# Modulated transformer block with differential attention, recurrence, Fourier mixing and gated MLP

A Trainium2 kernel in Tile, and a series of changes to it. Each change is traced through the code, then its result is given.

The kernel normalises and modulates 1152 tokens, runs Fourier, recurrent and two-softmax attention branches, projects their mix, and finishes with a gated MLP; many float32 products are made from a high and a low part by the three matmuls of `mm3`. The MLP runs in two passes, of five and then four token tiles, each over 22 hidden groups, and a group takes seven products on PE whose results ACT, DVE and POOL combine in `after` into `hid[g]`. The low half of `hid[g]` is a deferred call kept in `late`, and down-projection work waits in `units_q` until its due product and the running `credit` let it go. Between the passes a loop drains part of that queue while the generator `start_pass_b` builds `AV[1]`, and the same generator later writes the first five output tiles. Tile derives the semaphores from tile accesses and hands out slots by tag, so the order in which the Python code traces writes and reads decides what a reader sees.

## The inputs

The reference program's inputs, by name, type and shape:

~~~text
x_prompt: float32 [1, 128, 1024]
x_sample: float32 [1, 1024, 1024]
cache_k: float32 [1, 1, 128, 4, 2, 64]
cache_v: float32 [1, 1, 128, 4, 128]
state_lru: float32 [1, 1, 2, 256]
c: float32 [1, 1024]
c_ctx: float32 [1024]
w_mod: float32 [1, 1024, 6144]
b_mod: float32 [1, 6144]
g_pre_mix: float32 [1, 1024]
g_post_mix: float32 [1, 1024]
g_pre_ffn: float32 [1, 1024]
g_post_ffn: float32 [1, 1024]
w_in: float32 [1, 1024, 2304]
w_out: float32 [1, 1024, 1024]
w_lambda: float32 [1, 4, 64]
g_subln: float32 [1, 128]
conv_w: float32 [1, 4, 256]
conv_b: float32 [1, 256]
lru_wa: float32 [1, 2, 4, 64, 64]
lru_ba: float32 [1, 2, 256]
lru_wx: float32 [1, 2, 4, 64, 64]
lru_bx: float32 [1, 2, 256]
lru_lambda: float32 [1, 2, 256]
w_gate_up: float32 [1, 1024, 5632]
w_down: float32 [1, 2816, 1024]
~~~

## The kernel

This version passes the check below. Parts that the changes do not touch are left out, as marked.

~~~python
import math
from collections import deque
import numpy as np
import concourse.bass as bass
import concourse.tile as tile
from concourse import mybir
F32 = mybir.dt.float32
F32R = mybir.dt.float32r
AF = mybir.ActivationFunctionType
OP = mybir.AluOpType
AX = mybir.AxisListType
PSUM = bass.MemoryType.PSUM
P = 128
D = 1024
NL = 1024
NP = 128
T = NL + NP
NT = T // P
KT = D // P
CW = 384
NCH = T // CW
HID = 2816
NJ = HID // P
NH = 4
EPS = 1e-6
LI = 0.8 - 0.6 * math.exp(-0.3 * 0)
RG_C = 8.0
GAP = 3
TL = NL + GAP + NP
LCH = TL // 3
UNITS = [("xf", 0, 0), ("xf", 1, 0), ("k", 0, 0), ("k", 0, 1), ("k", 1, 0), ("k", 1, 1),
         ("q", 0, 0), ("q", 0, 1), ("xr", 0, 0), ("gr", 0, 0), ("xr", 1, 0), ("gr", 1, 0),
         ("q", 1, 0), ("q", 1, 1)]
_BASE = {"xr": 1536, "gr": 1792, "xf": 2048}
NU = len(UNITS)
_V = {}
# ... lines 37 to 42 left out
NV = _o
def _tables():
# ... lines 45 to 69 left out
    ang = np.tile(ang, (4, 1))
# ... lines 71 to 120 left out
_OUTS = {"y": (T, D), "new_k": (P, 512), "new_v": (P, 512), "new_h": (2, 256)}
def _body(tc, nc, A):
    PE, ACT, DVE, POOL, SP = nc.tensor, nc.scalar, nc.vector, nc.gpsimd, nc.sync
    def pool(name, bufs=1, side="left", space=None, **kw):
        if space is not None:
            kw["space"] = space
        return tc.alloc_tile_pool(name=name, bufs=bufs, side=side, **kw)
    def rdma(eng, out, in_):
        f = lambda v: v.bitcast(F32) if v.dtype == F32R else v
        eng.dma_start(f(out), f(in_))
    def copy(eng, out, in_):
        if eng is ACT:
            ACT.activation(out, in_, AF.Copy)
        else:
            eng.tensor_copy(out, in_)
    def lo(out, x, hi, eng=DVE):
        eng.tensor_tensor(out, x, hi.bitcast(F32), op=OP.subtract)
    def rstd(out, ssq, n, eps_ap=None):
        POOL.tensor_scalar(out, ssq, 1.0 / n, EPS if eps_ap is None else eps_ap,
                           op0=OP.mult, op1=OP.add)
        POOL.tensor_tensor(out, out, mhalf[:, :out.shape[1]], op=OP.pow)
    def mm3(out, wh, wl, xh, xl, first, last):
        PE.matmul(out, wh, xl, start=first, stop=False)
        PE.matmul(out, wh, xh, start=False, stop=False)
        PE.matmul(out, wl, xh, start=False, stop=last)
    QH = tc.dram_tile([512, T], F32, name="QH")
    QL = tc.dram_tile([512, T], F32, name="QL")
    KH = tc.dram_tile([512, T], F32, name="KH")
    KL = tc.dram_tile([512, T], F32, name="KL")
    VS = tc.dram_tile([T, 512], F32, name="VS")
    MH = tc.dram_tile([D, T], F32, name="MH")
    ML = tc.dram_tile([D, T], F32, name="ML")
    X1 = tc.dram_tile([T, D], F32, name="X1")
    FS = tc.dram_tile([5, P, D], F32, name="FS")
    H2B = tc.dram_tile([4, P, D], F32, name="H2B")
    GR = tc.dram_tile([2, 16, P], F32, name="GR")
    cp = pool("const")
    vec = cp.tile([P, NV], F32, name="vec")
    ident = cp.tile([P, P], F32, name="ident")
    mhalf = cp.tile([P, 16], F32, name="mhalf")
    M = cp.tile([P, 2, 48], F32, name="M")
    S1 = cp.tile([P, 2, KT], F32, name="S1")
    S2 = cp.tile([P, 2, KT], F32, name="S2")
    nlam = cp.tile([P, 1], F32, name="nlam")
    gsub = cp.tile([P, 1], F32, name="gsub")
    cm = cp.tile([P, KT, 32], F32, name="cm")
    V = {k: vec[:, s:e] for k, (s, e) in _V.items()}
    hp = pool("h")
    hh = hp.tile([P, KT, T], F32R, name="hh")
    hl = hp.tile([P, KT, T], F32R, name="hl")
# ... lines 171 to 173 left out
    xft = [fw.tile([P, T], F32, name=f"xft{u}") for u in range(2)]
    mm = pool("mm", bufs=2, space=PSUM)
    ax = pool("aux", bufs=1, space=PSUM, side="right")
    def aux(name, tag):
        return ax.tile([P, 512], F32, name=name, tag="aux" + tag)
    raws, wsl, xts, xch, xT = {}, {}, {}, {}, {}
    def load_x(t):
        n, i = divmod(t, 3)
        if i == 0:
            xch[n] = st.tile([P, 3, D], F32, name=f"x{n}", tag="x", bufs=4)
        xts[t] = xch[n][:, i]
        SP.dma_start(xts[t], A["x"][t * P:(t + 1) * P])
    def load_raw(i):
        raws[i] = wp.tile([P, D], F32, name=f"raw{i}", tag="raw", bufs=2)
        SP.dma_start(raws[i], A["w_in_u"][i])
    def split_w(i):
        w = wp.tile([P, 2, KT, P], F32R, name=f"w{i}", tag="w", bufs=4)
        r = raws.pop(i).rearrange("p (k c) -> p k c", c=P)
        copy(ACT, w[:, 0], r)
        lo(w[:, 1], r, w[:, 0])
        wsl[i] = w
    def mod_mm(bank, w, k):
        n = w.shape[1] // 4
        for j in range(4):
            PE.matmul(bank[32 * j:32 * j + 32, :n], cm[:, k], w[:, n * j:n * j + n],
                      start=(k == 0), stop=(k == KT - 1), tile_position=(0, 32 * j))
    def mod_rows(bank, pl, name, w):
        rows = pl.tile([P, 512], F32, name=f"rows{name}", tag="rows", bufs=1)
        copy(DVE, rows[:, :w], bank[:, :w])
        return rows
    def mod_cols(rows, name, c0, w, tag):
        nb = w // P
        bt = aux(f"modt{name}", tag)
        for b in range(nb):
            PE.transpose(bt[:, b * P:(b + 1) * P], rows[:, b * P:(b + 1) * P], ident)
        bv = bt[:, :nb * P].rearrange("p (b j q) -> p j b q", b=nb, q=32)
        cs = slice(c0 // P, c0 // P + 4 * nb)
        bm = V["b_mod"][:, cs].rearrange("p (j b) -> p j b", b=nb)
        for r in range(2):
            DVE.tensor_tensor(M[:, r, cs].rearrange("p (j b) -> p j b", b=nb),
                              bv[:, :, :, r], bm, op=OP.add)
    LD, LM = 3, 1
# ... lines 216 to 221 left out
    def load_wm0(s):
        for q in range(4):
            t = wm[s, q] = st.tile([P, 2, 2, 256], F32, name=f"wm{s}{q}", tag="wm", bufs=6)
            SP.dma_start(t.rearrange("p k g c -> p (k g c)"),
                         A["w_mod0"][s, :, D * q:D * (q + 1)])
# ... lines 227 to 235 left out
    ssx = st.tile([P, NT], F32, name="ssx")
    rsx = st.tile([P, NT], F32, name="rsx")
    junk = hh[:, KT - 1, 0:D]
    def norm_x(t):
        c = slice(t, t + 1)
        ACT.activation(junk, xts[t], AF.Square, accum_out=ssx[:, c])
        rstd(rsx[:, c], ssx[:, c], D)
        DVE.tensor_scalar(xts[t], xts[t], rsx[:, c], None, op0=OP.mult)
    def turn_x(n, k0, k1, eng):
        b = mm.tile([P, 3, 512], F32, name=f"tp{n}{k0}", tag="mm")
        for i in range(3):
            for k in range(k0, k1):
                PE.transpose(b[:, k - k0, i * P:(i + 1) * P],
                             xts[3 * n + i][:, k * P:(k + 1) * P], ident)
        if k0 == 0:
            xT[n] = st.tile([P, KT, CW], F32, name=f"xT{n}", tag="x", bufs=4)
        copy(eng, xT[n][:, k0:k1], b[:, :k1 - k0, :CW])
    def modulate(n, k):
        u = st.tile([P, CW], F32, name=f"u{n}_{k}", tag="u", bufs=3)
        c0 = n * CW
        for a, b, r in ([(0, CW, 0)] if n < 2 else [(0, 256, 0), (256, CW, 1)]):
            s, h = S1[:, r, k:k + 1], M[:, r, k:k + 1]
            x = xT[n][:, k, a:b]
            ACT.activation(hh[:, k, c0 + a:c0 + b], x, AF.Identity, scale=s, bias=h)
            DVE.tensor_scalar(u[:, a:b], x, s, h, op0=OP.mult, op1=OP.add)
        lo(hl[:, k, c0:c0 + CW], u, hh[:, k, c0:c0 + CW], POOL if (n + 2 * k) % 6 == 1 else DVE)
    rows0 = {}
    def mod0_mm(s):
        bank = aux(f"mod0{s}", "a")
        for k in range(KT):
            w = wm.pop((s, k // 2)) if k % 2 else wm[s, k // 2]
            for j in range(4):
                PE.matmul(bank[32 * j:32 * j + 32, :P], cm[:, k],
                          w[:, k % 2, j // 2, (j % 2) * P:(j % 2) * P + P],
                          start=(k == 0), stop=(k == KT - 1), tile_position=(0, 32 * j))
        rows0[s] = st.tile([P, P], F32, name=f"rows0{s}", tag="rows", bufs=1)
        copy(DVE, rows0[s], bank[:, :P])
    def mod0_cols(s):
        bt = aux(f"modt0{s}", "b")
        PE.transpose(bt[:, :P], rows0.pop(s), ident)
        ks = slice(2 * s, 2 * s + 2)
        v = lambda x: x.rearrange("p (g k) -> p g k", g=2)[:, :, ks]
        bv = bt[:, :P].rearrange("p (g j q) -> p g j q", g=2, j=2)
        for r in range(2):
            DVE.tensor_tensor(v(M[:, r, 0:16]), bv[:, :, :, r], v(V["b_mod"][:, 0:16]), op=OP.add)
            DVE.scalar_tensor_tensor(S1[:, r, ks], M[:, r, 8 + 2 * s:10 + 2 * s], 1.0,
                                     V["g_pre_mix"][:, ks], op0=OP.add, op1=OP.mult)
# ... lines 283 to 302 left out
    psu = [mm.tile([P, 3, 512], F32, name=f"pu{u}", tag="mm") for u in range(2)]
# ... lines 304 to 321 left out
    wl = st.tile([P, 4, 64], F32, name="wl")
# ... lines 323 to 325 left out
    pr = st.tile([P, 2, 64], F32, name="pr")
    for i in range(2):
        DVE.tensor_tensor(pr[:, i], wl[:, 2 * i], wl[:, 2 * i + 1], op=OP.mult)
    dt = st.tile([P, 2], F32, name="dt")
# ... lines 330 to 334 left out
    def mod_gen(mb):
        w = {}
        def load(i):
            s, k = divmod(i, KT)
            w[i] = mb.tile([P, D], F32, name=f"wmb{i}", tag="wmb", bufs=3)
            SP.dma_start(w[i], A["w_mod1"][k * P:(k + 1) * P, s * D:(s + 1) * D])
# ... lines 341 to 360 left out
        gt = mb.tile([P, 2, 2, KT], F32, name="gt")
# ... lines 362 to 368 left out
        gs = mb.tile([32, P], F32, name="gs")
# ... lines 370 to 372 left out
    HT = T // 2
    def store_mix(stage, k, src, parts=3):
        w = T // parts
        for q in range(parts):
            c = slice(q * w, (q + 1) * w)
            mh = stage.tile([P, w], F32R, name=f"mh{k}{q}", tag="mh", bufs=1)
            ml = stage.tile([P, w], F32R, name=f"ml{k}{q}", tag="ml", bufs=1)
# ... lines 380 to 387 left out
    def fft_gen(f):
        ld = {}
        for n, shp in (("dft_g", [P, 2, P]), ("dft_p", [P, 2, P]),
                       ("alt_row", [1, 512]), ("alt_col", [P, 2])):
            ld[n] = f.tile(shp, F32, name=n)
# ... lines 393 to 395 left out
        def load_dl(i):
            dl[i] = f.tile([P, 512], F32, name=f"dl{i}", tag="dl", bufs=4)
            SP.dma_start(dl[i], A["dft_l"][:, i % 8 // 4, i % 4])
# ... lines 399 to 402 left out
        g = f.tile([P, 2, 4, 256], F32, name="fg")
        gx = f.tile([1, 2, P], F32, name="gx")
        gp = f.tile([P, 2, 2, P], F32, name="gp")
        for u in range(2):
            x = xft[u]
            rev = x[:, 1023:512:-1]
            for i, op in ((0, OP.add), (1, OP.subtract)):
                e = f.tile([P, 512], F32, name=f"fe{u}{i}", tag="fe", bufs=2)
# ... lines 411 to 430 left out
        for u in range(2):
            us = slice(u * P, (u + 1) * P)
            yb = f.tile([P, T], F32, name=f"fy{u}", tag="fy", bufs=1)
            sb = f.tile([P, 512], F32, name=f"fsb{u}", tag="fsb", bufs=1)
# ... lines 435 to 462 left out
    WAITC, WAITG = 9.0, 0.8
    def lru_consts(f):
        lw = f.tile([P, 2, 2, 2, P], F32, name="lw")
        SP.dma_start(lw, A["lru_w"])
        spn = f.tile([P, 2, 4], F32, name="spn")
        tmp = f.tile([P, 4], F32, name="sptmp")
        ACT.activation(tmp, V["lam"], AF.Exp, scale=-1.0)
        ACT.activation(tmp, tmp, AF.Ln, bias=1.0)
        DVE.tensor_scalar(spn[:, 0], tmp, -RG_C, None, op0=OP.mult)
        DVE.tensor_scalar(spn[:, 1], tmp, RG_C, None, op0=OP.mult)
        nh = f.tile([P, 2, 2], F32, name="nh")
        return lw, spn, nh
    xin, ggr, lru = {}, {}, {}
    def until(*names):
        while not all(n in lru for n in names):
            yield 0.3
    def lru_gates(f, lw):
        for u in range(2):
# ... lines 481 to 484 left out
            xc = f.tile([P, TL], F32, name=f"xc{u}", tag="xc", bufs=1)
# ... lines 486 to 495 left out
            for d in range(2):
# ... lines 497 to 499 left out
                r = f.tile([P, TL], F32, name=f"r{u}{d}", tag="r", bufs=2)
                i_ = f.tile([P, TL], F32, name=f"i{u}{d}", tag="i", bufs=2)
# ... lines 502 to 510 left out
    def lru_scans(f, spn, nh, d):
        for u in range(2):
# ... lines 513 to 516 left out
            a = f.tile([P, TL], F32, name=f"a{u}{d}", tag="a", bufs=2)
            th = f.tile([P, TL], F32, name=f"th{u}{d}", tag="th", bufs=3)
# ... lines 519 to 558 left out
    def rope_gen(f, isk, u, a, b):
# ... lines 560 to 573 left out
        for p_, (m, o, op) in enumerate(((a, b, OP.subtract), (b, a, OP.add))):
            for c0, c1 in ((0, HT), (HT, T)):
                w, e = c1 - c0, min(c1, NL) - c0
                y = f.tile([P, HT], F32, name=f"ry{n}{p_}{c0}", tag="ry", bufs=1)
                z = f.tile([P, HT], F32, name=f"rz{n}{p_}{c0}", tag="rz", bufs=1)
# ... lines 579 to 585 left out
                yh = f.tile([P, HT], F32R, name=f"ryh{n}{p_}{c0}", tag="ryh", bufs=1)
                yl = f.tile([P, HT], F32R, name=f"ryl{n}{p_}{c0}", tag="ryl", bufs=1)
# ... lines 588 to 594 left out
    class Queue:
        def __init__(self, wait):
            self.wait, self.ready, self.items = wait, 0.0, deque()
        def step(self):
            while self.items:
                try:
                    return next(self.items[0]) or self.wait
                except StopIteration:
                    self.items.popleft()
            return 0.0
        def run(self, now):
            while self.items and self.ready <= now:
                self.ready = max(self.ready, now - 1.0) + self.step()
        def drain(self):
            while self.items:
                self.step()
# ... lines 611 to 613 left out
    def tick(dt):
        clock[0] += dt
        for q in (qr, qf, *ql, qm):
            q.run(clock[0])
    def drain_lru():
        while any(q.items for q in ql):
            tick(1.0)
    P_ = {}
    def evac(i, ps):
# ... lines 623 to 626 left out
        elif kind == "xr":
            if u == 0:
# ... lines 629 to 635 left out
                for v in range(2):
                    ggr[v] = rs.tile([P, T], F32, name=f"ggr{v}")
# ... lines 638 to 644 left out
            x = P_["res"].tile([P, NL + NP + 8], F32, name=f"xpad{u}", tag="xpad", bufs=1)
# ... lines 646 to 654 left out
        else:
# ... lines 656 to 658 left out
            ab = f.tile([P, T], F32, name=f"ab{i}", tag=f"ab{p}", bufs=1)
# ... lines 660 to 667 left out
    kq["rope"] = f.tile([P, 2, NL], F32, name="rope")
    SP.dma_start(kq["rope"], A["rope"])
    kq["nk"] = f.tile([P, 512], F32, name="nk")
    P_["mb"] = pool("mb", side="right")
    P_["fftw"] = pool("fftw", side="right")
    qm.items.append(mod_gen(P_["mb"]))
    qf.items.append(fft_gen(P_["fftw"]))
    vw = {}
    def load_v(half):
        hi = wp.tile([P, KT, 256], F32R, name=f"vwh{half}", tag="w", bufs=4)
        lw = wp.tile([P, KT, 256], F32R, name=f"vwl{half}", tag="w", bufs=4)
        for q in range(2):
            r = wp.tile([P, 4, 256], F32, name=f"vr{half}{q}", tag="raw", bufs=2)
            SP.dma_start(r.rearrange("p k c -> p (k c)"),
                         A["w_in_v"][half, :, q * D:(q + 1) * D])
            copy(ACT, hi[:, 4 * q:4 * q + 4], r)
            lo(lw[:, 4 * q:4 * q + 4], r, hi[:, 4 * q:4 * q + 4])
        vw[half] = (hi, lw)
    for i in range(2, NU):
        ps = mm.tile([P, 3, 512], F32, name=f"pu{i}", tag="mm")
        w = wsl.pop(i)
        for k in range(KT):
            for n in range(NCH):
# ... lines 691 to 701 left out
    def load_head(h):
        ks = kv.tile([P, 2, 1280], F32R, name=f"ks{h}", tag="ks", bufs=2)
        v = kv.tile([P, 10, P], F32, name=f"av{h}", tag="av", bufs=2)
        hs = slice(h * P, (h + 1) * P)
        for half, src in ((0, KH), (1, KL)):
            s = src[hs].rearrange("(m d) t -> d m t", m=2)
            ps_ = slice(64 * half, 64 * half + 64)
            rdma(SP, ks[ps_, :, 0:NL], s[:, :, 0:NL])
            rdma(SP, ks[ps_, :, NL + P:], s[:, :, NL:])
# ... lines 711 to 714 left out
        ck = kv.tile([P, 2, P], F32, name=f"ck{h}", tag="ck", bufs=1)
        SP.dma_start(ck, A["cache_kt"][:, 2 * h:2 * h + 2])
        heads[h] = (ks, v, ck)
    def load_q(h, c):
        q = kv.tile([P, 2, 2, CW], F32R, name=f"qs{h}{c}", tag="qs", bufs=2)
        hs = slice(h * P, (h + 1) * P)
        for half, (s0, s1) in ((0, (QH, QL)), (1, (QL, QH))):
            ps_ = slice(64 * half, 64 * half + 64)
            for st_, src in ((0, s0), (1, s1)):
                s = src[hs].rearrange("(m d) t -> d m t", m=2)
                rdma(SP, q[ps_, st_], s[:, :, c * CW:(c + 1) * CW])
        qsl[h, c] = q
    ckh = {}
    def cache_hi(h):
        ckh[h] = kv.tile([P, 2, P], F32R, name=f"ckh{h}", tag="ckh", bufs=1)
        copy(ACT, ckh[h], heads[h][2])
    def cache_lo(h):
        ks, v, ck = heads[h]
        copy(DVE, ks[0:64, :, NL:NL + P], ckh[h][0:64].bitcast(F32))
        lo(ks[64:128, :, NL:NL + P], ck[64:128], ckh[h][64:128])
    mm.release()
    vp = pool("vps", bufs=6, space=PSUM, reuse_waits="tile")
    load_v(1)
    def v_tile(half, t, b):
        cs = slice(256 * half, 256 * half + 256)
        ts_ = slice(t * P, (t + 1) * P)
        b = b[:, :256]
        for k in range(KT):
            mm3(b, hh[:, k, ts_], hl[:, k, ts_], vw[half][0][:, k], vw[half][1][:, k],
                k == 0, k == KT - 1)
            yield k
        if half:
            vs = vst[:, t % 8]
        else:
            vs = (kq["nk"][:, 256 * (t % 2):256 * (t % 2) + 256] if t % 4 > 1 else
                  wp.tile([P, D], F32, name=f"vs{t}", tag="raw", bufs=2)[:, :256])
# ... lines 751 to 754 left out
    for t in range(NT):
        for k in v_tile(0, t, vp.tile([P, 512], F32, name=f"v0{t}", tag="v")):
# ... lines 757 to 767 left out
    vst = wp.tile([P, 8, 256], F32, name="vst", tag="w", bufs=4)
    def v_second():
        for t in range(NT):
            yield from v_tile(1, t, aux(f"v1{t}", "ab"[t % 2]))
    vgen = v_second()
    def v_steps(n):
        for _ in range(n):
            next(vgen, None)
    def load_wo(k):
        wor[k] = al.tile([P, D], F32, name=f"wor{k}", tag="wor", bufs=2)
        SP.dma_start(wor[k], A["w_out"][k * P:(k + 1) * P])
    def split_wo(k, n):
        c = slice(512 * n, 512 * n + 512)
        copy(ACT, woh[:, k, c], wor[k][:, c])
    def split_wo_lo(k, n):
        c = slice(512 * n, 512 * n + 512)
        lo(wol[:, k, c], wor[k][:, c], woh[:, k, c])
    LEAD, VS1, VS2, VS3, V1, V2 = 3, 3, 2, 3, 8, 44
    units = [(h, t) for h in range(NH) for t in range(NT)]
    N = len(units)
    U = {}
    def scores(n, m, part=(0, 3)):
# ... lines 790 to 795 left out
        if part[0] == 0:
            U[n]["b", m] = sc.tile([P, 3, 512], F32, name=f"s{n}{m}", tag="s")
# ... lines 798 to 806 left out
        nm = aw.tile([P, 1], F32, name=f"nm{n}{m}", tag=f"nm{m}", bufs=2)
        DVE.tensor_reduce(nm, s, axis=AX.XY, op=OP.max, negate=True)
        U[n]["s", m] = (s, nm, nb * w)
    def expo(n, m):
        s, nm, w = U[n]["s", m]
        p = aw.tile([P, 9 * P], F32, name=f"p{n}{m}", tag=f"p{m}", bufs=2)
        ss = aw.tile([P, 1], F32, name=f"ss{n}{m}", tag=f"ss{m}", bufs=8)
        ACT.activation(p[:, :w].rearrange("p (n c) -> p n c", n=s.shape[1]), s, AF.Exp,
                       bias=nm, accum_out=ss)
        U[n]["p", m] = (p, ss)
    def coef(n):
        d = U[n]
        c = aw.tile([P, 1], F32, name=f"c{n}", tag="c", bufs=2)
        DVE.reciprocal(c, d["p", 1][1])
        DVE.scalar_tensor_tensor(c, c, nlam, d["p", 0][1], op0=OP.mult, op1=OP.mult)
        d["c"] = c
    def weights(n, eng):
        d = U[n]
        nk = 9 * P if units[n][1] < 8 else P
        w = aw.tile([P, 9 * P], F32, name=f"wt{n}", tag="wt", bufs=3)
# ... lines 827 to 829 left out
        else:
            POOL.tensor_scalar(w[:, :nk], p1, d["c"], 1.0, op0=OP.mult, op1=OP.mult)
            POOL.tensor_tensor(w[:, :nk], w[:, :nk], p0, op=OP.add)
        d["w"] = w
    def tgroup(n, g, eng, extra=None):
        d = U[n]
        b = tp.tile([P, 512], F32, name=f"t{n}{g}", tag="tp")
        kn = 3 if units[n][1] < 8 else 1
        for i in range(kn):
            PE.transpose(b[:, i * P:(i + 1) * P], d["w"][:, (3 * g + i) * P:(3 * g + i + 1) * P],
                         ident)
        if extra is not None:
            PE.transpose(b[:, CW:], U[extra]["on"], ident)
        th = aw.tile([P, CW], F32, name=f"th{n}{g}", tag="wth", bufs=6)
        copy(eng, th[:, :kn * P], b[:, :kn * P])
        d["t", g] = th
        return b
    def pv(n, g):
# ... lines 848 to 851 left out
        if g == 0:
            d["o"] = tp.tile([P, P], F32, name=f"o{n}", tag="o")
        kn, v0 = (3, 3 * g) if lat else (1, 9)
        for i in range(kn):
            PE.matmul(d["o"], d["t", g][:, i * P:(i + 1) * P], v[:, v0 + i],
                      start=(g == 0 and i == 0), stop=((g == 2 and i == 2) or not lat))
    def ocopy(n):
        o = aw.tile([P, P], F32, name=f"ob{n}", tag="ob", bufs=3)
        copy(ACT, o, U[n]["o"])
        U[n]["o"] = o
    def osquare(n):
        d = U[n]
        o = d["o"]
        jk = aw.tile([P, P], F32, name=f"jk{n}", tag="jk", bufs=1)
        so = aw.tile([P, 1], F32, name=f"so{n}", tag="so", bufs=4)
        ACT.activation(jk, o, AF.Square, accum_out=so)
        d["so"] = so
    def oscale1(n):
        d = U[n]
        e0 = aw.tile([P, 1], F32, name=f"e{n}", tag="e0", bufs=4)
        s0 = d["p", 0][1]
        POOL.tensor_scalar(e0, s0, EPS, s0, op0=OP.mult, op1=OP.mult)
        rstd(d["so"], d["so"], P, e0)
    def oscale2(n):
        d = U[n]
        on = aw.tile([P, P], F32, name=f"on{n}", tag="on", bufs=3)
        DVE.tensor_scalar(on, d["o"], d["so"], None, op0=OP.mult)
        d["on"] = on
    stg = {}
    def finish_hi(n, ps):
        h, t = units[n]
        c, i = divmod(t, 3)
        if i == 0:
            stg[h, c] = (al.tile([P, CW], F32R, name=f"mxh{n}", tag="mxh", bufs=2),
                         al.tile([P, CW], F32R, name=f"mxl{n}", tag="mxl", bufs=2))
        s = slice(i * P, (i + 1) * P)
        ACT.activation(stg[h, c][0][:, s], ps, AF.Copy, scale=gsub)
# ... lines 889 to 900 left out
    def load_mix(t, ks=((0, KT),)):
        if t not in mt:
            mt[t] = [mx.tile([P, KT, P], F32R, name=f"mt{n}{t}", tag=f"mt{n}", bufs=2)
                     for n in "hl"]
        for k0, k1 in ks:
            for dst, src in zip(mt[t], (MH, ML)):
                rdma(SP, dst[:, k0:k1], src[k0 * P:k1 * P, t * P:(t + 1) * P]
                     .rearrange("(k p) t -> p k t", p=P))
    def load_x1in(t):
        xt[t] = mx.tile([P, D], F32, name=f"x1{t}", tag="x1", bufs=2)
        SP.dma_start(xt[t], A["x"][t * P:(t + 1) * P])
    KORD = [4, 5, 6, 7, 0, 1, 2, 3]
    def grow(dst, gi, r):
        s = GR[gi, 8 * r:8 * r + 8, :]
        SP.dma_start(dst, bass.AP(tensor=s.tensor, offset=s.offset, ap=[[0, P], [1, D]]))
    def oproj_mm(t, o):
        a, b = mt.pop(t)
        for n in range(2):
            c = slice(512 * n, 512 * n + 512)
            for ki, k in enumerate(KORD):
                mm3(o[n], a[:, k], b[:, k], woh[:, k, c], wol[:, k, c], ki == 0, ki == KT - 1)
                if ki % 2:
                    yield
    def rstd2(v):
        POOL.tensor_scalar(v[:, 0:1], v[:, 0:1], v[:, 1:2], D * EPS, op0=OP.add, op1=OP.add)
        POOL.tensor_tensor(v[:, 0:1], v[:, 0:1], mhalf[:, 0:1], op=OP.pow)
    otm = {}
    def oproj_sq(t, n):
        if n == 0:
            otm[t] = mo.tile([P, 2, 512], F32, name=f"tm{t}", tag="tm", bufs=2)
        ACT.activation(otm[t][:, n], opsum[t][n], AF.Square, accum_out=ovec[:, t, n:n + 1])
    def oproj_post1(t):
        o, tm, v = opsum.pop(t), otm[t], ovec[:, t]
        x = xt[t].rearrange("p (n c) -> p n c", c=512)
        rstd2(v)
# ... lines 936 to 944 left out
    def oproj_post2(t):
        tm, v = otm[t], ovec[:, t]
        x = xt[t].rearrange("p (n c) -> p n c", c=512)
        for n in range(2):
            DVE.tensor_scalar(tm[:, n], x[:, n], v[:, 2:3], None, op0=OP.mult)
    opsum = {}
    def op_gen():
        for t in range(NT):
            if t == 0:
                load_mix(1)
                load_x1in(1)
            opsum[t] = [op[t % 2].tile([P, 512], F32, name=f"op{t}{n}", tag=f"op{n}")
                        for n in range(2)]
            for ki, _ in enumerate(oproj_mm(t, opsum[t])):
                yield t, ki
    opg = op_gen()
    def has(n):
        return 0 <= n < N
    def lat(n):
        return has(n) and units[n][1] < 8
# ... lines 965 to 971 left out
    for n in range(N + 7):
        a, t_, v, c = n, n - 3, n - 4, n - 6
        if n == LEAD:
# ... lines 975 to 979 left out
            woh = wo.tile([P, KT, D], F32R, name="woh")
            wol = wo.tile([P, KT, D], F32R, name="wol")
# ... lines 982 to 984 left out
            G1 = mx.tile([P, D], F32, name="G1")
            ovec = mx.tile([P, NT, 4], F32, name="ovec")
# ... lines 987 to 1009 left out
        on_dve = n % 3 == 0
        bt = tgroup(t_, 0, ACT, c if has(c) and not lat(t_) else None) if has(t_) else None
        if has(v - 1):
            osquare(v - 1)
# ... lines 1014 to 1018 left out
        if N < n < N + 7:
            next(opg)
        if has(a):
            scores(a, 1, (0, 1))
# ... lines 1023 to 1026 left out
        if has(n - 1):
            coef(n - 1)
            if not on_dve:
                weights(n - 1, POOL)
        if has(a):
            scores(a, 1, (1, 3))
# ... lines 1033 to 1038 left out
        elif has(c) and not has(t_):
            bt = tp.tile([P, 512], F32, name=f"tl{n}", tag="tp")
# ... lines 1041 to 1047 left out
        if N < n < N + 7:
            next(opg)
        if has(a):
            expo(a, 1)
# ... lines 1052 to 1066 left out
    al.release()
    aw.release()
    kv.release()
    PT, NS0, NS, HK, HK0, KO2, HQ = (5, 4), 4, 9, (7, 7), (2, 3), 5, 1
    ring = pool("ring", side="right")
    raw = [ring.tile([P, 2, D], F32, name="raw_gu0")]
    t2, t3 = [ring.tile([P, 512], F32, name=n) for n in ("t2", "t3")]
    slots = [ring.tile([P, 2, 512], F32R, name=f"gu{i}") for i in range(NS0)]
    avp = pool("av", side="right", reuse_waits="tile")
    AV = [[avp.tile([P, 7, 4, 64 * PT[0]], F32R, name=f"av0{h}") for h in range(2)]]
    mo = pool("mo", side="right")
    def load_gu(g):
        SP.dma_start(raw[g % 2].rearrange("p a c -> p (a c)"), A["w_gu"][g % NJ])
    PRODS = (0, 3, 1, 4, 6, 2, 5)
    def weight_sums(g):
        r = raw[g % 2]
        POOL.tensor_tensor(t3, r[:, 1, 512:], r[:, 1, :512], op=OP.subtract)
        POOL.tensor_tensor(t2, t3, r[:, 0, :512], op=OP.add)
        POOL.tensor_tensor(r[:, 1, :512], r[:, 1, :512], r[:, 0, :512], op=OP.subtract)
    def prep(q):
        g, p = divmod(q, 7)
        if g >= 2 * NJ:
            return
        r = raw[g % 2]
# ... lines 1091 to 1093 left out
        src = (b11, t2, b21, t3, b12, b21, b22)[p]
        w = slots[q % NS]
        copy(ACT, w[:, 0], src)
        lo(w[:, 1], src, w[:, 0])
        if p == 2:
            POOL.tensor_tensor(b21, b21, t2, op=OP.subtract)
        elif p == 5 and g + 1 < 2 * NJ:
            weight_sums(g + 1)
        elif p == 6 and g + 2 < 2 * NJ:
            load_gu(g + 2)
    def token_split(dst, u, i, vs, src):
        c = slice(64 * i, 64 * i + 64)
        copy(ACT, dst[0][:, vs, :, c], src)
        lo(dst[1][:, vs, :, c], src, dst[0][:, vs, :, c])
    def token_operands1(dst, u, i):
        token_split(dst, u, i, slice(0, 2), u[:, 0:4:2])
        token_split(dst, u, i, slice(2, 3), u[:, 3:4])
        a11, a21, a12, a22 = [u[:, j] for j in range(4)]
        POOL.tensor_tensor(a22, a21, a22, op=OP.add)
        POOL.tensor_tensor(a21, a11, a21, op=OP.subtract)
        POOL.tensor_tensor(a11, a22, a11, op=OP.subtract)
        POOL.tensor_tensor(a12, a12, a11, op=OP.subtract)
    def token_operands2(dst, u, i):
        token_split(dst, u, i, slice(3, 7), u)
    hu, hb = {}, {}
    def h2_turn(t, q):
        tm = otm[t].rearrange("p n c -> p (n c)")
        hb[t, q] = b = dn.tile([P, 512], F32, name=f"ot{t}{q}", tag="dn")
        for i in range(4):
            k = 4 * q + i
            PE.transpose(b[:, i * P:(i + 1) * P], tm[:, k * P:(k + 1) * P], ident)
    def h2_mod(t, q):
        r = 0 if t < 8 else 1
        if q == 0:
            hu[t] = mo.tile([P, 4, 4, 64], F32, name=f"ou{t}", tag="ou", bufs=1)
        u, b = hu[t], hb.pop((t, q))
        for i in range(4):
            k = 4 * q + i
            o, x = u[:, 2 * q:2 * q + 2, i], b[:, i * P:(i + 1) * P].rearrange("p (h c) -> p h c", h=2)
            if t == 8 or q == HQ:
                ACT.activation(o, x, AF.Identity, scale=S2[:, r, k:k + 1],
                               bias=M[:, r, 24 + k:25 + k])
# ... lines 1136 to 1138 left out
    def h2_store(t):
        SP.dma_start(H2B[t - PT[0]], hu[t].rearrange("p a k c -> p (a k c)"))
    load_mix(2)
    oproj_sq(0, 0)
# ... lines 1143 to 1147 left out
    for t, ki in opg:
        if ki == 6 and t + 2 < NT:
            load_mix(t + 2)
        if t > 1 and ki == 3:
            oproj_sq(t, 0)
            if t - 2 < PT[0] and t > 2:
                token_operands2(AV[0], hu[t - 2], t - 2)
        if t == 2 and ki in HK0:
            h2_turn(0, HK0.index(ki))
            if ki == HK0[1]:
                h2_mod(0, 0)
                h2_mod(0, 1)
                token_operands1(AV[0], hu[0], 0)
        if (t, ki) == (2, KO2):
            token_operands2(AV[0], hu[0], 0)
        for q in range(2):
            if t > 1 and ki == HK[q]:
                h2_turn(t - 1, q)
        if ki == 7:
            oproj_sq(t, 1)
            oproj_post1(t)
            if t > 1:
                h2_mod(t - 1, 0)
                h2_mod(t - 1, 1)
                if PT[0] <= t - 1 < 7:
                    h2_store(t - 1)
            oproj_post2(t)
            if 1 < t <= PT[0]:
                token_operands1(AV[0], hu[t - 1], t - 1)
            if t + 2 < NT:
                load_x1in(t + 2)
        if t == 6 and ki == 0:
            load_gu(0)
        if t >= 7 and ki in (2, 4) and 2 * (t - 7) + (ki == 4) < NS0:
            prep(2 * (t - 7) + (ki == 4))
    op[1].release()
# ... lines 1184 to 1187 left out
    slots += [fp.tile([P, 2, 512], F32R, name=f"gu{i}") for i in range(NS0, NS)]
    raw.append(fp.tile([P, 2, D], F32, name="raw_gu1"))
    load_gu(1)
    h2_store(7)
    draw, dwt, hid, acc, units_q = {}, {}, {}, {}, deque()
    LEADQ = 6
    def product(q):
        g, p = divmod(q, 7)
        a, w = PRODS[p], slots[q % NS]
        ah, al_ = AV[g // NJ]
        n = 64 * PT[g // NJ]
        i = q % 6
        b = (ga if i < 4 else gb).tile([P, 512], F32, name=f"g{q}", tag=f"g{i}")[:, :n]
# ... lines 1201 to 1203 left out
        return b
    TMP, late = {}, []
    def after(q, b):
        g, p = divmod(q, 7)
        n = 64 * PT[g // NJ]
        def tmp(tag, new=False):
            if new:
                TMP[tag] = fp.tile([P, 64 * PT[0]], F32, name=f"{tag}{g}", tag=tag, bufs=1)
            return flat(TMP[tag][:, :n])
        def add(out, x):
            DVE.tensor_tensor(out, flat(b), x, op=OP.add)
        flat = lambda x: x.rearrange("p (t c) -> p t c", c=64)
        half = lambda h: TMP["h"][:, :2 * n].rearrange("p (t h c) -> p t h c", h=2, c=64)[:, :, h]
        if p == 0:
            copy(ACT, tmp("s1", True), flat(b))
        elif p == 1:
            add(tmp("u2", True), tmp("s1"))
        elif p == 2:
            TMP["h"] = fp.tile([P, P * PT[0]], F32, name=f"hf{g}", tag="hf", bufs=1)
            add(half(0), tmp("s1"))
            ACT.activation(half(0), half(0), AF.Silu)
        elif p == 3:
            add(tmp("u3", True), tmp("u2"))
        elif p == 4:
            add(half(1), tmp("u3"))
            add(tmp("u2"), tmp("u2"))
        elif p == 5:
            add(tmp("u3"), tmp("u3"))
            ACT.activation(tmp("u3"), tmp("u3"), AF.Silu)
            POOL.tensor_tensor(half(1), half(1), tmp("u3"), op=OP.mult)
        else:
            add(tmp("u2"), tmp("u2"))
            DVE.tensor_tensor(half(0), half(0), tmp("u2"), op=OP.mult)
            h = TMP["h"][:, :2 * n]
            hid[g] = fp.tile([P, 2, P * PT[0]], F32R, name=f"hd{g}", tag="hd", bufs=4)
            copy(ACT, hid[g][:, 0, :2 * n], h)
            late.append(lambda: lo(hid[g][:, 1, :2 * n], h, hid[g][:, 0, :2 * n]))
    def load_d(i):
        if i < 2 * NJ:
            draw[i] = fp.tile([P, 2, 512], F32, name=f"dr{i}", tag="dr", bufs=2)
            SP.dma_start(draw[i].rearrange("p a c -> p (a c)"), A["w_down"][i % NJ])
    def split_d(i, w=None):
        if i >= 2 * NJ:
            return
        if w is None:
            w = fp.tile([P, 2, 2, 512], F32R, name=f"dw{i}", tag="dw", bufs=3)
            w = [w[:, :, a] for a in range(2)]
        r = draw.pop(i)
        for a in range(2):
            copy(ACT, w[a][:, 0], r[:, a])
            lo(w[a][:, 1], r[:, a], w[a][:, 0])
        dwt[i] = w
        if i + 2 == NJ:
            stage[0] = fp.tile([P, 4, 4, 64], F32, name="ub0", tag="dr", bufs=2)
            load_stage(0)
        else:
            load_d(i + 2)
    def down_mms(b, ip, js, t, n):
        ts_ = slice(t * P, (t + 1) * P)
        for j in js:
            h = hid[NJ * ip + j]
            w = dwt[NJ * ip + j // 2 * 2 + n][j % 2]
            mm3(b, h[:, 0, ts_], h[:, 1, ts_], w[:, 0], w[:, 1], j == js[0], j == js[-1])
    def down(ip, js, t, n, post=None):
        b = dn.tile([P, 512], F32, name=f"d{ip}{js[0]}_{t}{n}", tag="dn")
        down_mms(b, ip, js, t, n)
        if js[0] == 0:
            if n == 0:
                acc[ip, t] = ac.tile([P, D], F32, name=f"acc{ip}{t}", tag=f"acc{t}", bufs=1)
        o = acc[ip, t][:, 512 * n:512 * n + 512]
        if js[0] == 0:
            copy(ACT, o, b)
        else:
            DVE.tensor_tensor(o, b, o, op=OP.add)
        if post is not None:
            post(t, n)
        elif ip == 0 and js[-1] == NJ - 1:
            SP.dma_start(FS[t][:, 512 * n:512 * n + 512], o)
    stage = {}
    def load_stage(t):
        SP.dma_start(stage[t].rearrange("p a k c -> p (a k c)"), H2B[t])
    def start_pass_b():
        nonlocal avp
        avp.release()
        avp = pool("avb", side="right", reuse_waits="tile")
        AV.append([avp.tile([P, 7, 4, 64 * PT[1]], F32R, name=f"av1{h}") for h in range(2)])
        G2 = avp.tile([P, D], F32, name="G2")
        jk = avp.tile([P, 512], F32, name="fj")
        fv = avp.tile([P, PT[0], 2], F32, name="fv")
        stage[1] = G2.rearrange("p (a k c) -> p a k c", a=4, c=64)
        for t in (2, 3):
            stage[t] = avp.tile([P, 4, 4, 64], F32, name=f"ub{t}", tag="xr", bufs=2)
        for t in range(1, 4):
            load_stage(t)
        for t in range(PT[1]):
            token_operands1(AV[1], stage[t], t)
            yield
        yield
        yield
        for t in range(PT[1]):
            token_operands2(AV[1], stage[t], t)
            if t == 0:
                load_d(NJ)
            yield
        yield True
        grow(G2, 1, 0)
        while units_q and units_q[0][1] == 0:
            yield
        for t in range(PT[0]):
            a, x = [avp.tile([P, D], F32, name=f"{n}{t}", tag="xr", bufs=2) for n in ("fa", "xr")]
            SP.dma_start(a, FS[t])
            SP.dma_start(x, X1[t * P:(t + 1) * P])
            for _ in range(4):
                yield
            for n in range(2):
                ACT.activation(jk, a[:, 512 * n:512 * n + 512], AF.Square,
                               accum_out=fv[:, t, n:n + 1])
                POOL.tensor_tensor(a[:, 512 * n:512 * n + 512], a[:, 512 * n:512 * n + 512],
                                   G2[:, 512 * n:512 * n + 512], op=OP.mult)
                yield
                yield
            rstd2(fv[:, t])
            yield
            for n in range(2):
                c = slice(512 * n, 512 * n + 512)
                DVE.scalar_tensor_tensor(x[:, c], a[:, c], fv[:, t, 0:1], x[:, c],
                                         op0=OP.mult, op1=OP.add)
                yield
            SP.dma_start(A["y"][t * P:(t + 1) * P], x)
            yield
    load_d(0)
    load_d(1)
    nprep, H8, QD, QD0 = NS0, 4, 3, 5
    extra = None
    HOLD, KEEP = 10, 8
    for g in range(2 * NJ):
        ip, j = divmod(g, NJ)
        nt = PT[ip]
        if j % 2 == 0:
            credit = 0.01
        for p in range(7):
            q = 7 * g + p
            while nprep <= q + LEADQ:
                prep(nprep)
                nprep += 1
# ... lines 1349 to 1359 left out
            after(q, b)
            if late and p == 0:
                late.pop()()
            if j % 2 and p in (2, 5) and (ip, j, p) != (0, NJ - 1, 5):
                split_d(NJ * ip + j - 1 + (p == 5))
            credit += 2 * nt / 14
            if extra is not None:
                if next(extra, 1):
                    extra = None
            if units_q and units_q[0][1] < ip and units_q[0][0] <= q:
                down(*units_q.popleft()[1:])
            while (units_q and units_q[0][1] == ip and credit >= 1 and units_q[0][0] <= q
                   and (ip or j < NJ - 2 or len(units_q) > HOLD)):
                down(*units_q.popleft()[1:])
                credit -= 1
        if j % 2 and j < NJ - 1:
            for n in range(2):
                for t in range(nt):
                    units_q.append((q + (QD0 if j == 1 else QD), ip, (j - 1, j), t, n))
        if j == NJ - 1 and ip == 0:
            for n in range(2):
                for t in range(nt):
                    units_q.append((q + (QD0 if j == 1 else QD), ip, (j - 1, j), t, n))
            extra = start_pass_b()
            step, ready = 0, False
            while len(units_q) > KEEP or not ready:
                if units_q:
                    down(*units_q.popleft()[1:])
                step += 1
                if step == 2:
                    late.pop()()
                if step >= 2 and not ready:
                    ready = next(extra)
                if step == 9:
                    split_d(NJ - 1)
            for i, u in enumerate(units_q):
                units_q[i] = (q + 2 * i + 1,) + u[1:]
    avp.release()
    fin = pool("fin", side="right", reuse_waits="tile")
    G2 = [fin.tile([P, D], F32, name=f"G2{r}") for r in range(2)]
    for r in range(2):
        grow(G2[r], 1, r)
    fv = fin.tile([P, NT, 2], F32, name="fv")
    xr = {}
    def load_x1(t):
        xr[t] = fin.tile([P, D], F32, name=f"xr{t}", tag="xr", bufs=4)
        SP.dma_start(xr[t], X1[t * P:(t + 1) * P])
    for t in range(PT[0], NT):
        load_x1(t)
    def out_tile(t):
        x = xr[t].rearrange("p (n c) -> p n c", c=512)
        for n in range(2):
            DVE.scalar_tensor_tensor(x[:, n], fg.pop((t, n)), fv[:, t, 0:1], x[:, n],
                                     op0=OP.mult, op1=OP.add)
            if t == NT - 1:
                SP.dma_start(A["y"][t * P:(t + 1) * P, 512 * n:512 * n + 512], x[:, n])
        if t < NT - 1:
            SP.dma_start(A["y"][t * P:(t + 1) * P], xr[t])
    fg = {}
    def post(t, n):
        o = acc[1, t][:, 512 * n:512 * n + 512]
        t += PT[0]
        jk = fin.tile([P, 512], F32, name=f"fj{t}{n}", tag="fj", bufs=1)
        ACT.activation(jk, o, AF.Square, accum_out=fv[:, t, n:n + 1])
        g = fg[t, n] = fin.tile([P, 512], F32, name=f"fg{t}{n}", tag="fg", bufs=4)
        DVE.tensor_tensor(g, o, G2[0 if t < 8 else 1][:, 512 * n:512 * n + 512], op=OP.mult)
        if n:
            rstd2(fv[:, t])
        elif t > PT[0]:
            out_tile(t - 1)
    late.pop()()
    while units_q:
        down(*units_q.popleft()[1:])
    for t in range(PT[1]):
        for n in range(2):
            down(1, (NJ - 2, NJ - 1), t, n, post)
    out_tile(NT - 1)
    fin.release()
# ... lines 1438 to 1444 left out
def kernel(**inputs):
    import concourse.bacc as _bacc
    from concourse.bass_utils import run_bass_kernel_spmd as _run
    arrays = _layout(inputs)
    nc = _bacc.Bacc("TRN2", target_bir_lowering=False, num_devices=1)
    A = {}
    for n, a in arrays.items():
        A[n] = nc.dram_tensor("in_" + n, a.shape, mybir.dt.from_np(a.dtype), kind="ExternalInput").ap()
    for n, s in _OUTS.items():
        A[n] = nc.dram_tensor("out_" + n, s, F32, kind="ExternalOutput").ap()
# ... lines 1455 to 1463 left out
~~~

## The check

Each version is built for the chip and then run in the instruction-level simulator with its race detector on. The run must end, and the outputs must be finite and agree with the reference within bounds. A version can fail by a data race (a PSUM bank conflict among them), a semaphore race, a deadlock, NaN or inf, wrong values, a read of memory that it has not written, or a refusal by the build. The simulator fills memory that was never written with NaN and refuses most reads of bytes that still belong to an earlier tile. Tile gives a tile its slot at its first write; tiles of one tag take their slots in the order in which the code first writes them, while other ready work may be reordered; a deadlock over slots is found when the kernel is built.

## Change 1, to the kernel above

~~~diff
--- before.py
+++ after.py
@@ -1427,7 +1427,6 @@
             rstd2(fv[:, t])
         elif t > PT[0]:
             out_tile(t - 1)
-    late.pop()()
     while units_q:
         down(*units_q.popleft()[1:])
     for t in range(PT[1]):
~~~

The change deletes the `late.pop()()` call that stood between the `post` function and the final `while units_q` loop. Two things are to be checked: whether `hid[g][:, 1]` of the last group is written before `down(1, (NJ - 2, NJ - 1), t, n, post)` reads it, and whether every unit left in `units_q` reads only `hid` tiles whose `lo` was traced earlier.

At `p == 6`, `after` takes `hid[g]` under `tag="hd", bufs=4`, writes `hid[g][:, 0]` with `copy(ACT, ...)` and appends the subtraction for `hid[g][:, 1]` to `late`. The loop's pop needs `p == 0`, so group g is served at product 7(g + 1), except group 21, which the pass-change loop serves at its step 2. The last group, 2 * NJ - 1 = 43, appends at q = 307, the final product. All code from there to `fin.release()` is printed, and no pop of `late` is left in it, so that lambda never runs.

`down(1, (NJ - 2, NJ - 1), 0, 0, post)` reaches this group at j = 21, and the third matmul of `mm3` reads `h[:, 1, ts_]`. With four slots, those bytes still belong to the group four earlier. The read is refused; a chip would add that group's stale low part.

The last append to `units_q` comes at j = 19 and covers `hid[40]` and `hid[41]`. Their low halves are traced at q = 287 and q = 294, so the `while units_q` loop is sound. The fault lies in the last pair alone.

Verdict: it reads memory that it has not written, or goes out of bounds.

Result: the version read memory that it had not written, or went out of bounds.

~~~text
RuntimeError: Attempt to read data for sbuf tensor hd43_14333 (id: 1339) accessed memory that's potentially conflicting with
  - hd39_13686 (line 1238, 
~~~

## Change 2, to the kernel above

~~~diff
--- before.py
+++ after.py
@@ -1067,7 +1067,8 @@
     al.release()
     aw.release()
     kv.release()
-    PT, NS0, NS, HK, HK0, KO2, HQ = (5, 4), 4, 9, (7, 7), (2, 3), 5, 1
+    PD = ()
+    PT, NS0, NS, HK, HK0, KO2, HQ, MD = (5, 4), 4, 9, (7, 7), (2, 3), 5, 1, 2
     ring = pool("ring", side="right")
     raw = [ring.tile([P, 2, D], F32, name="raw_gu0")]
     t2, t3 = [ring.tile([P, 512], F32, name=n) for n in ("t2", "t3")]
@@ -1230,7 +1231,7 @@
         elif p == 5:
             add(tmp("u3"), tmp("u3"))
             ACT.activation(tmp("u3"), tmp("u3"), AF.Silu)
-            POOL.tensor_tensor(half(1), half(1), tmp("u3"), op=OP.mult)
+            (POOL if g % NJ >= MD else DVE).tensor_tensor(half(1), half(1), tmp("u3"), op=OP.mult)
         else:
             add(tmp("u2"), tmp("u2"))
             DVE.tensor_tensor(half(0), half(0), tmp("u2"), op=OP.mult)
@@ -1251,7 +1252,7 @@
         r = draw.pop(i)
         for a in range(2):
             copy(ACT, w[a][:, 0], r[:, a])
-            lo(w[a][:, 1], r[:, a], w[a][:, 0])
+            lo(w[a][:, 1], r[:, a], w[a][:, 0], POOL if i in PD else DVE)
         dwt[i] = w
         if i + 2 == NJ:
             stage[0] = fp.tile([P, 4, 4, 64], F32, name="ub0", tag="dr", bufs=2)
@@ -1381,15 +1382,15 @@
                 for t in range(nt):
                     units_q.append((q + (QD0 if j == 1 else QD), ip, (j - 1, j), t, n))
             extra = start_pass_b()
-            step, ready = 0, False
-            while len(units_q) > KEEP or not ready:
-                if units_q:
-                    down(*units_q.popleft()[1:])
+            step = 0
+            while len(units_q) > KEEP or not step:
+                down(*units_q.popleft()[1:])
                 step += 1
                 if step == 2:
                     late.pop()()
-                if step >= 2 and not ready:
-                    ready = next(extra)
+                if step >= 2 and extra:
+                    if next(extra):
+                        ready = True
                 if step == 9:
                     split_d(NJ - 1)
             for i, u in enumerate(units_q):
~~~

The change moves one `half(1)` multiply to DVE for `g % NJ < 2`, adds an engine choice with empty `PD`, and ends the pass-change loop on `KEEP` and `step` alone. Two things are to be checked: whether `extra` has traced every `token_operands2(AV[1], ...)` before the first `product` that reads `AV[1]`, and whether `grow(G2, 1, 0)` follows the last read of `stage[1]`.

Each first-pass pair queues 10 units, and 14 products of 10/14 credit drain 10. At j = 20 and 21 a pop needs `len(units_q) > HOLD`, so the ten of pair (18, 19) stay and ten of (20, 21) join: 20. Going down to `KEEP` = 8 takes 12 steps, with `next(extra)` at steps 2 to 12, eleven calls. The generator yields four times after `token_operands1`, twice bare, four times after `token_operands2`, then `yield True`, the eleventh. Every `AV[1]` write is traced before product 154, the first to read it.

`grow(G2, 1, 0)` stands behind `yield True` and so runs on call twelve, in group 22. `stage[1]`, a view of `G2`, is last read by `token_operands2` for t = 1 on call eight, and Tile holds the DMA behind that read. The main loop's `next(extra, 1)` never meets `True`, so the `y` tiles are still traced.

The moved multiply reads only the SBUF tiles `half(1)` and `u3`, whose writers Tile tracks. Empty `PD` leaves every `lo` of `split_d` on DVE.

Verdict: it passes the check.

Result: the version passed the check.

## Change 3, to the kernel above

~~~diff
--- before.py
+++ after.py
@@ -1375,7 +1375,7 @@
         if j % 2 and j < NJ - 1:
             for n in range(2):
                 for t in range(nt):
-                    units_q.append((q + (QD0 if j == 1 else QD), ip, (j - 1, j), t, n))
+                    units_q.append((q + 3, ip, (j - 1, j), t, n))
         if j == NJ - 1 and ip == 0:
             for n in range(2):
                 for t in range(nt):
~~~

The change queues the units of every pair before the last at `q + 3`, so the pair ending at `j == 1` becomes due two products earlier. Two things are to be checked: whether that pair's `hid` halves and `dwt` tiles are written before its first `down`, and whether each `acc[1, t]` takes its slot only after `acc[0, t]` has been stored to `FS`.

The first pair is queued at q = 13, so it is now due at 16. `split_d(0)` and `split_d(1)` are traced at q = 9 and 12. `hid[0]` gets its low half at q = 7 and `hid[1]` at q = 14, by the pop under `p == 0`. At q = 16 the credit is 0.01 + 3 × 10/14, about 2.15, and two units go. In the second pass the pair is queued at q = 167 and due at 170; its splits come at 163 and 166, its low halves at 161 and 168. Every operand is traced before its `down`.

The pass-change loop leaves eight first-pass units, renumbered to 154, 156, up to 168. Each is popped at its number, and each stores its half of `acc[0, t]` to `FS`; the last, t = 4 with n = 1, goes at q = 168. The first `acc[1, t]` is allocated at q = 170. Tag `acc{t}` has `bufs=1`, so its first write also waits for the release of `acc[0, t]`, which depends on the store's read.

Verdict: it passes the check.

Result: the version passed the check.

## Change 4, on top of change 2

~~~diff
--- before.py
+++ after.py
@@ -1380,7 +1380,7 @@
         if j == NJ - 1 and ip == 0:
             for n in range(2):
                 for t in range(nt):
-                    units_q.append((q + (QD0 if j == 1 else QD), ip, (j - 1, j), t, n))
+                    units_q.append((q + 3, ip, (j - 1, j), t, n))
             extra = start_pass_b()
             step = 0
             while len(units_q) > KEEP or not step:
@@ -1428,7 +1428,6 @@
             rstd2(fv[:, t])
         elif t > PT[0]:
             out_tile(t - 1)
-    late.pop()()
     while units_q:
         down(*units_q.popleft()[1:])
     for t in range(PT[1]):
~~~

The change writes `q + 3` for units queued at `j == NJ - 1` of the first pass, and deletes the `late.pop()()` call before the final `while units_q` loop. Two things are to be checked: whether those units come due only after the `hid` and `dwt` tiles they read are written, and whether `hid[2 * NJ - 1][:, 1]` is written before the last `down` calls read it.

At j = 21, `QD0 if j == 1 else QD` gives `QD` = 3, so `q + 3` is the same number. The pass-change loop pops without looking at it, and the eight units kept are renumbered afterwards. The ten units of pair (18, 19) go in steps 1 to 10, so (20, 21) begins at step 11. `late.pop()()` at step 2 has written `hid[21][:, 1]`; `split_d(20)` ran at q = 149 and `split_d(21)` at step 9. These units read written tiles.

The last group, 2 * NJ - 1, appends its low-half lambda at `p == 6` of q = 307. The loop's pop needs `p == 0`, which would be q = 308, past the end. The printed tail runs straight to `down(1, (NJ - 2, NJ - 1), t, n, post)`, whose third `mm3` matmul at j = 21 reads `hid[2 * NJ - 1][:, 1]`.

Only half 0 of that tile was written. Under `bufs=4` the other half still belongs to the group four before, and the read is refused; a chip would sum stale low parts.

Verdict: it reads memory that it has not written, or goes out of bounds.

Result: the version read memory that it had not written, or went out of bounds.

~~~text
RuntimeError: Attempt to read data for sbuf tensor hd43_14333 (id: 1339) accessed memory that's potentially conflicting with
  - hd39_13686 (line 1239, 
~~~

## Change 5, on top of change 2

~~~diff
--- before.py
+++ after.py
@@ -1382,9 +1382,10 @@
                 for t in range(nt):
                     units_q.append((q + (QD0 if j == 1 else QD), ip, (j - 1, j), t, n))
             extra = start_pass_b()
-            step = 0
-            while len(units_q) > KEEP or not step:
-                down(*units_q.popleft()[1:])
+            step, ready = 0, False
+            while len(units_q) > KEEP or not ready:
+                if units_q:
+                    down(*units_q.popleft()[1:])
                 step += 1
                 if step == 2:
                     late.pop()()
~~~

The change makes the pass-change loop run until `units_q` is down to `KEEP` and `ready` is set, and pops a unit only if one remains. Two things are to be checked: whether `extra` has traced all `token_operands2(AV[1], ...)` calls when the loop ends, and whether any `next(extra)` after `ready` leaves `G2` unwritten until `stage[1]` has been read.

`extra` first runs at step 2 and is called on every later step. Its yields are four after `token_operands1`, two bare, four after `token_operands2`, and `yield True` as the eleventh, so `ready` becomes true at step 12, and the `token_operands2` calls fall at steps 8 to 11. `units_q` starts with 20 units: ten of pair (18, 19), which `len(units_q) > HOLD` held back at j = 20 and 21, and ten of (20, 21). After 12 pops it holds 8, which is `KEEP`. Both halves of the condition turn false on the same step, `if units_q:` is never false, and all of `AV[1]` is traced when the loop ends.

No step follows step 12, so no `next(extra)` follows `ready` inside the loop. The twelfth call comes in group 22 after product 154 and runs `grow(G2, 1, 0)`. `stage[1]` is a view of `G2`, and its last reader, `token_operands2` for t = 1, was traced at step 9. Tile makes the DMA into `G2` wait for it, so no operand is overwritten early.

Verdict: it passes the check.

Result: the version passed the check.

## Change 6, to the kernel above

~~~diff
--- before.py
+++ after.py
@@ -1251,7 +1251,7 @@
         r = draw.pop(i)
         for a in range(2):
             copy(ACT, w[a][:, 0], r[:, a])
-            lo(w[a][:, 1], r[:, a], w[a][:, 0])
+            lo(w[a][:, 1], r[:, a], w[a][:, 0], POOL if i % NJ < 2 else DVE)
         dwt[i] = w
         if i + 2 == NJ:
             stage[0] = fp.tile([P, 4, 4, 64], F32, name="ub0", tag="dr", bufs=2)
~~~

The change moves the `lo` subtraction in `split_d` from DVE to POOL for the first two down-weight tiles of each pass. Two things are to be checked: whether POOL may read `draw` and write the `dw` tile, with the values DVE would give, before `down_mms` reads it, and whether slots of tag `dr` are reused only after POOL's reads without a circular wait.

`lo` on POOL reads `r[:, a]` and `w[a][:, 0]` and writes `w[a][:, 1]`, all tiles of `fp` in SBUF; no PSUM is touched. The Trainium skill's "GPSIMD Engine Reference" says that the ordinary elementwise path computes in fp32, as VectorE does, so the subtraction gives the same low part. The four tiles are i = 0, 1, 22 and 23, split at q = 9, 12, 163 and 166. Their first units are due at 18 and 172, and Tile puts PE's reads behind POOL's write.

`dr` has two slots. `load_d(2)` and `load_d(3)` reuse those of tiles 0 and 1, and `load_d(24)` and `load_d(25)` those of 22 and 23, so their DMAs wait for the ACT and POOL reads. Apart from work traced earlier on ACT and POOL, those reads wait only for the earlier loads, for ACT's copies, and for a `dw` slot. With `bufs=3`, tiles 0 and 1 get fresh ones; 22 takes that of 19, last read at step 10 of the pass-change loop; 23 takes that of 20, last read at q = 158. All are traced earlier, and none needs the later load, so no circle closes.

Verdict: it passes the check.

Result: the version passed the check.

## Change 7, to the kernel above

~~~diff
--- before.py
+++ after.py
@@ -1388,8 +1388,9 @@
                 step += 1
                 if step == 2:
                     late.pop()()
-                if step >= 2 and not ready:
-                    ready = next(extra)
+                if step >= 2 and extra:
+                    if next(extra):
+                        ready = True
                 if step == 9:
                     split_d(NJ - 1)
             for i, u in enumerate(units_q):
~~~

The change keeps the pass-change loop's condition but calls `next(extra)` on every step from the second on, setting `ready` when it returns a true value. Two things are to be checked: whether any `next(extra)` after `ready` keeps `grow(G2, 1, 0)` behind the last read of `stage[1]`, and whether all `token_operands2(AV[1], ...)` calls are traced before the loop ends.

`start_pass_b` yields ten times with no value: four after `token_operands1`, two bare, four after `token_operands2`. Its eleventh is `yield True`. Calls begin at step 2, one per step, so `ready` is set at step 12. The queue enters with 20 units, since `HOLD` = 10 keeps the ten of pair (18, 19) through j = 20 and 21 and ten of (20, 21) are appended. Twelve pops leave 8, equal to `KEEP`, so the loop ends on the very step that sets `ready`, with no further call inside it. `grow(G2, 1, 0)` is reached by the twelfth call, after product 154. The last read of `stage[1]`, by `token_operands2` for t = 1, belongs to call eight, and Tile keeps the write into `G2` behind it.

The four `token_operands2` calls run on calls seven to ten, steps 8 to 11, inside the loop. Product 154 is the first with `g // NJ` equal to 1, and it is traced after the loop. Each operand of `AV[1]` is written before PE reads it.

Verdict: it passes the check.

Result: the version passed the check.
